# Two-layer trunk with gated FFNs and a three-part token mixer

A Trainium2 kernel in raw Bass, and a series of changes to it. Each change is traced through the code, then its result is given.

Each of two layers runs an FFN, a mixer (gated recurrence, biased attention and short convolution) and a second FFN on a 256 x 1024 activation. The sync queue streams 168 weight units per layer into a six-slot ring `raw`. ScalarE copies each unit to a high part in `wsp[:, slot, 0, :]`, VectorE subtracts that from `raw` to give a low part, and TensorE sums three high/low products in PSUM. In the mixer, VectorE writes exponents into `D`, ScalarE exponentiates them there, and VectorE multiplies them into `KL` and `QL` for seven halving levels and one last step. Orders between engines, and many within one, come from counting semaphores such as `raw_loaded`, `hi_done`, `split_done`, `unit_used`, `exponents`, `decays` and `level_in`.

## The inputs

The reference program's inputs, by name, type and shape:

~~~text
x: float32 [1, 256, 1024]
norm_w: float32 [2, 6, 1024]
ffn1_wg: float32 [2, 1024, 2816]
ffn1_wu: float32 [2, 1024, 2816]
ffn1_wd: float32 [2, 2816, 1024]
mix_w_in: float32 [2, 1024, 3584]
mix_w_out: float32 [2, 1024, 1024]
hg_lb: float32 [2, 512]
hg_norm_w: float32 [2, 128]
conv_w: float32 [2, 3, 256]
ffn2_wg: float32 [2, 1024, 2816]
ffn2_wu: float32 [2, 1024, 2816]
ffn2_wd: float32 [2, 2816, 1024]
rel_bias: float32 [32, 4]
~~~

## The kernel

This version passes the check below. Parts that the changes do not touch are left out, as marked.

~~~python
from contextlib import ExitStack
import math
import concourse.bass as bass
from concourse import mybir
LAYERS, SEQ, DM, DFF = 2, 256, 1024, 2816
P = 128
TILES = SEQ // P
KT = DM // P
HG_HEADS, AT_HEADS, AT_DIM = 4, 4, 64
HG_WIDTH, AT_WIDTH, CV_WIDTH, TAPS = HG_HEADS * P, AT_HEADS * AT_DIM, 256, 3
BUCKETS, MAX_DIST = 32, 1024
EPS = 1e-6
NORMS = 6
FT = DFF // P
RING = 6
HALF = 512
FFN_UNITS = 3 * FT
W_IN_BLOCKS = {"hq": 0, "hf": 4, "hi": 8, "hg": 12, "aq": 16, "ak": 18, "av": 20, "cb": 22, "cc": 24, "ch": 26}
PAIRS = [("hf", 0), ("hf", 2), ("hq", 0), ("hq", 2), ("aq", 0), ("ak", 0), ("av", 0), ("hi", 0), ("hi", 2),
         ("hg", 0), ("hg", 2), ("cc", 0), ("ch", 0), ("cb", 0)]
TOKEN_MAJOR = ("hi", "av")
OUT_ORDER = [4, 5, 6, 7, 0, 1, 2, 3]
NPAIR = len(PAIRS)
MIX_UNITS = 2 * NPAIR + KT
UNITS = 2 * FFN_UNITS + MIX_UNITS
FFN_BASE = [0, FFN_UNITS + MIX_UNITS]
MIX_BASE = FFN_UNITS
LEAD = 5
LEVELS = [64, 32, 16, 8, 4, 2, 1]
NLV = len(LEVELS)
FIRST_LEVEL_STEP = 3
MASKED = -1e30
ACT_STEPS, DVE_STEPS = 34, 266
E_MAX = 1e30
def bucket(dist):
    dist = max(dist, 0)
    exact = BUCKETS // 2
    if dist < exact:
        return dist
    return min(BUCKETS - 1, exact + int(math.log(dist / exact) / math.log(MAX_DIST / exact) * (BUCKETS - exact)))
class Count:
    def __init__(self, semaphore, *rounds):
        self.semaphore, self.rounds, self.n, self.loops = semaphore, rounds, 0, []
    def enter(self, register):
        self.loops.append((register, self.n))
    def leave(self, times):
        each = self.rounds[len(self.loops) - 1]
        _, before = self.loops.pop()
        assert self.n - before == each, (self.n - before, each)
        self.n = before + each * times
    def done(self, instruction):
        instruction.then_inc(self.semaphore, 1)
        self.n += 1
    def wait(self, engine):
        value = self.n
        for (register, _), each in zip(self.loops, self.rounds):
            value = register * each + value
        engine.wait_ge(self.semaphore, value)
def trunk(nc, x_in, norm_w, f1_wg, f1_wu, f1_wd, w_in, w_out, hg_lb, hg_nw, conv_w,
          f2_wg, f2_wu, f2_wd, rel_bias, dist_onehot, out, bias_scratch):
    f32, f32r, u32 = mybir.dt.float32, mybir.dt.float32r, mybir.dt.uint32
    ALU, ACT, AX = mybir.AluOpType, mybir.ActivationFunctionType, mybir.AxisListType
    ffn_w = [(f1_wg, f1_wu, f1_wd), (f2_wg, f2_wu, f2_wd)]
    with ExitStack() as ctx:
        def sb(name, shape, dt=f32):
            return ctx.enter_context(nc.sbuf_tensor(name, shape, dt))
        def sem(name):
            return ctx.enter_context(nc.semaphore(name))
# ... lines 69 to 95 left out
        Q = sb("Q", [P, HG_HEADS, SEQ])
        B = sb("B", [P, HG_HEADS, SEQ])
        K = sb("K", [P, HG_HEADS, SEQ])
        D = sb("D", [P, HG_HEADS, SEQ])
        KL = sb("KL", [P, HG_HEADS, SEQ])
        QL = sb("QL", [P, HALF])
        S = sb("S", [P, HG_HEADS * TILES, P])
        S10 = sb("S10", [P, HG_HEADS, P])
        V = sb("V", [P, TILES, HG_WIDTH])
        G = sb("G", [P, HG_HEADS, SEQ])
        AQ = sb("AQ", [P, 2, SEQ])
        KZ = sb("KZ", [P, AT_HEADS, SEQ])
        AV = sb("AV", [P, TILES, AT_WIDTH])
        PA = sb("PA", [P, AT_HEADS, P])
        PB = sb("PB", [P, AT_HEADS, SEQ])
        PTA = sb("PTA", [P, AT_HEADS, P])
        PTB = sb("PTB", [P, 2, AT_HEADS, P])
        C = sb("C", [P, 2, SEQ])
        U = sb("U", [P, 2, SEQ + 2])
        Y = sb("Y", [P, 2, SEQ])
# ... lines 116 to 124 left out
        Z = ctx.enter_context(nc.psum_tensor("Z", [P, 2, HALF], f32))
        ACC = ctx.enter_context(nc.psum_tensor("ACC", [P, 4, HALF], f32))
        AUX = ctx.enter_context(nc.psum_tensor("AUX", [P, 2, HALF], f32))
        raw_loaded = [sem(f"raw_loaded{i}") for i in range(RING)]
        hi_done, split_done, unit_used = sem("hi_done"), sem("split_done"), sem("unit_used")
        consts_loaded, x_loaded, onehot_loaded = sem("consts_loaded"), sem("x_loaded"), sem("onehot_loaded")
        nw_loaded = [sem(f"nw_loaded{i}") for i in range(3)]
        pool_chain, consts_ready, bias_ready = sem("pool_chain"), sem("consts_ready"), sem("bias_ready")
        brow_ps, brow_sb, scratch_written, hankel_loaded = (
            sem("brow_ps"), sem("brow_sb"), sem("scratch_written"), sem("hankel_loaded"))
        bias_ps, bias_sb, lb_shifted, lb_exp = sem("bias_ps"), sem("bias_sb"), sem("lb_shifted"), sem("lb_exp")
        rs_raw, xn_ready, xpose_done, xhi_done, xlo_done = (
            sem("rs_raw"), sem("xn_ready"), sem("xpose_done"), sem("xhi_done"), sem("xlo_done"))
        acc_ready, x_done = sem("acc_ready"), sem("x_done")
        e_ready, z_free, h_ready = sem("e_ready"), sem("z_free"), sem("h_ready")
        act_chain, dve_chain = sem("act_chain"), sem("dve_chain")
        z_evac, r2_ready, logf_ready = sem("z_evac"), sem("r2_ready"), sem("logf_ready")
        exponents, decays, level_in, level_ps, level_out = (
            sem("exponents"), sem("decays"), sem("level_in"), sem("level_ps"), sem("level_out"))
        qk_ps, logits, probs, pnorm, pT_ps, pT, at_ps = (
            sem("qk_ps"), sem("logits"), sem("probs"), sem("pnorm"), sem("pT_ps"), sem("pT"), sem("at_ps"))
        gate_e, gate_done, conv_in, mix_f, mix_hi, mix_lo = (
            sem("gate_e"), sem("gate_done"), sem("conv_in"), sem("mix_f"), sem("mix_hi"), sem("mix_lo"))
        o_ps, o_sq, ss_ps, o_rs, out_done = sem("o_ps"), sem("o_sq"), sem("ss_ps"), sem("o_rs"), sem("out_done")
        block = ctx.enter_context(nc.Block())
        @block.sync
        def _(sp):
            def load(layer, u, src, more=0, rounds=0, slots=1):
                if u < RING and rounds == 0:
                    sp.wait_ge(split_done, layer * (UNITS + u - RING + 1))
                else:
                    if slots:
                        sp.wait_ge(split_done, layer * UNITS + more + (u - RING + slots))
                sp.dma_start(raw[:, u % RING, :].rearrange("p (k n) -> p k n", n=src.shape[-1]), src)\
                  .then_inc(raw_loaded[u % RING], 16)
            def cols(w, layer, c):
                n = w.shape[2]
                return bass.AP(tensor=w.tensor, offset=sp.snap(layer * (w.shape[1] * n) + c),
                               ap=[[n, P], [P * n, KT], [1, P]])
            def rows(w, layer, r):
                n = w.shape[2]
                return bass.AP(tensor=w.tensor, offset=sp.snap(layer * (w.shape[1] * n) + r * n),
                               ap=[[n, P], [P * n, 1], [1, n]])
            with sp.Fori(0, LAYERS) as layer:
                def ffn(f):
                    wg, wu, wd = ffn_w[f]
                    base = FFN_BASE[f]
                    load(layer, base + 0, cols(wg, layer, 0))
                    load(layer, base + 1, cols(wu, layer, 0))
                    load(layer, base + 2, cols(wg, layer, P))
                    load(layer, base + 3, cols(wu, layer, P))
                    load(layer, base + 4, rows(wd, layer, 0))
                    with sp.Fori(0, (FT - 2) // 2) as j:
                        for i in range(2):
                            at = (base + 5 + 3 * i)
                            load(layer, at, cols(wg, layer, j * (2 * P) + (2 + i) * P), j * RING, 1)
                            load(layer, at + 1, cols(wu, layer, j * (2 * P) + (2 + i) * P), j * RING, 1)
                            load(layer, at + 2, rows(wd, layer, j * (2 * P) + (1 + i) * P), j * RING, 1)
                    load(layer, base + FFN_UNITS - 1, rows(wd, layer, DFF - P))
                ffn(0)
                starts = [(W_IN_BLOCKS[name] + first + c) * P for name, first in PAIRS for c in range(2)]
                starts += [kt * P for kt in OUT_ORDER] + [None]
                for i, start in enumerate(starts[:-1]):
                    load(layer, MIX_BASE + i, cols(w_in, layer, start) if i < 2 * NPAIR else rows(w_out, layer, start),
                         slots=0 if start == 0 else 2 if starts[i + 1] == 0 else 1)
                ffn(1)
            for t in range(TILES):
                sp.wait_ge(x_done, LAYERS * NORMS - TILES + t + 1)
                sp.dma_start(out[0, t * P:(t + 1) * P, :], x[:, t, :]).then_inc(out_done, 16)
            sp.wait_ge(out_done, 16 * TILES)
        @block.gpsimd
        def _(pool):
            chained = [0]
            def link(ins):
                ins.then_inc(pool_chain, 1)
                chained[0] += 1
                pool.wait_ge(pool_chain, chained[0])
            def norm_load(i, layer):
                row = norm_w[bass.ds(layer, 1), i:i + 1, :].rearrange("a b n -> (a b) n")
                pool.dma_start(nw[:, i % 3, :], row.broadcast_to([P, DM])).then_inc(nw_loaded[i % 3], 16)
            link(pool.memset(ident[:, :], 0.0))
            link(pool.affine_select(out=ident[:, :], in_=ident[:, :], compare_op=ALU.not_equal, fill=1.0,
                                    base=0, pattern=[[-1, P]], channel_multiplier=1))
            pool.memset(eps_c[:, :], EPS).then_inc(consts_ready, 1)
            link(pool.memset(flip[:, :], 0.0))
            link(pool.affine_select(out=flip[:, :], in_=flip[:, :], compare_op=ALU.not_equal, fill=1.0,
                                    base=1 - P, pattern=[[1, P]], channel_multiplier=1))
            link(pool.memset(ones[:, :], 1.0))
            link(pool.memset(level_mask[:, :, :], 1.0))
            for n, m in enumerate(LEVELS):
                part = level_mask[:, n, :].rearrange("p (j m) -> p j m", m=m)
                link(pool.affine_select(out=part, in_=part, compare_op=ALU.is_ge, fill=0.0, base=0,
                                        pattern=[[-2 * m, P // (2 * m)], [0, m]], channel_multiplier=1))
                link(pool.affine_select(out=part, in_=part, compare_op=ALU.is_ge, fill=0.0, base=m - 1,
                                        pattern=[[2 * m, P // (2 * m)], [0, m]], channel_multiplier=-1))
            link(pool.memset(keep[:, :, :], 1.0))
            link(pool.memset(keep[:, :, 0:1], 0.0))
            link(pool.memset(KZ[:, :, :], 0.0))
            link(pool.memset(KL[:, :, :], 0.0))
            pool.memset(U[:, :, :], 0.0).then_inc(consts_ready, 1)
            pool.wait_ge(brow_sb, 1)
            pool.dma_start(bias_scratch, brow[:, :]).then_inc(scratch_written, 16)
            pool.wait_ge(scratch_written, 16)
            hankel = bass.AP(tensor=bias_scratch.tensor, offset=0, ap=[[1, P], [3 * P, AT_HEADS], [1, 2 * P]])
            pool.dma_start(S[:, :, :].rearrange("p (h a) b -> p h (a b)", a=2), hankel).then_inc(hankel_loaded, 16)
            pool.wait_ge(bias_sb, 1)
            pool.affine_select(out=bias[:, :, :], in_=bias[:, :, :], compare_op=ALU.is_ge, fill=MASKED, base=P,
                               pattern=[[0, AT_HEADS], [-1, 2 * P]], channel_multiplier=1).then_inc(bias_ready, 1)
            with pool.Fori(0, LAYERS) as layer:
                for i in range(NORMS):
                    j = i - 3
                    back = layer * NORMS + 2 * (j // 2) + 2 if j >= 0 else layer * (NORMS + 2 * (j // 2) + 2)
                    pool.wait_ge(x_done if j % 2 else xn_ready, back)
                    norm_load(i, layer)
            for i in range(3):
                pool.wait_ge(nw_loaded[i], 16 * 2 * LAYERS)
        @block.scalar
        def _(act):
# ... lines 243 to 255 left out
            with act.Fori(0, LAYERS) as layer:
                chain.enter(layer)
                def U_(u, more=0):
                    return layer * UNITS + more + u
                def split(u, more=0, rounds=0):
                    act.wait_ge(raw_loaded[u % RING], (layer * (UNITS // RING) + rounds + (u // RING + 1)) * 16)
                    act.wait_ge(unit_used, layer * UNITS if u < RING else U_(u - RING + 1, more))
                    act.activation(wsp[:, u % RING, 0, :], raw[:, u % RING, :], ACT.Copy).then_inc(hi_done, 1)
                def inverse_rms(src, t, n):
                    chain.done(act.activation(junk, src, ACT.Square, accum_out=st[:, t, 0:1]))
                    chain.wait(act)
                    chain.done(act.activation(st[:, t, 1:2], st[:, t, 0:1], ACT.Ln, bias=eps_c[:, :], scale=1.0 / DM))
                    chain.wait(act)
                    act.activation(st[:, t, 2:3], st[:, t, 1:2], ACT.Exp, scale=-0.5).then_inc(rs_raw, 1)
                def pre(s):
                    for t in range(TILES):
                        act.wait_ge(x_done, layer * NORMS + 2 * s + (0 if s == 0 else t - 1))
                        inverse_rms(x[:, t, :], t, s)
                    for t in range(TILES):
                        for h in range(2):
                            act.wait_ge(xpose_done, layer * 12 + 4 * s + 2 * t + h + 1)
                            act.activation(xT[:, 0, 4 * h:4 * h + 4, t * P:(t + 1) * P],
                                           AUX[:, h, :].rearrange("p (k n) -> p k n", k=4), ACT.Copy)\
                               .then_inc(xhi_done, 1)
                def post(s):
                    for t in range(TILES):
                        if t == 0:
                            act.wait_ge(acc_ready, layer * 3 + s + 1)
                        else:
                            act.wait_ge(unit_used, U_((FFN_UNITS, FFN_BASE[1], UNITS)[s]))
                        inverse_rms(ACC[:, 2 * t:2 * t + 2, :].rearrange("p a b -> p (a b)"), t, s)
                def ffn(f):
                    base = FFN_BASE[f]
                    def gate(g, more=0):
                        used = 3 * g if g else 1
                        act.wait_ge(unit_used, U_(base + used + 1, more))
                        act.activation(ff[g % 2][:, 0:SEQ], Z[:, g % 2, 0:SEQ], ACT.Exp, scale=-1.0)\
                           .then_inc(e_ready, 1)
                    for g in range(2):
                        gate(g)
                        for i in range(3):
                            split(base + LEAD + 3 * g + i)
                    with act.Fori(0, (FT - 4) // 2) as j:
                        for g in range(2, 4):
                            gate(g, j * RING)
                            for i in range(3):
                                split(base + LEAD + 3 * g + i, j * RING, j)
                    last = FT - 2
                    gate(last)
                    split(base + FFN_UNITS - 1)
                    if f == 0:
                        split(base + FFN_UNITS)
                    gate(last + 1)
                    if f == 0:
                        for i in range(1, LEAD):
                            split(base + FFN_UNITS + i)
                def mixer():
                    base = MIX_BASE
                    def evac(p, dst, src):
                        act.activation(dst, src, ACT.Copy).then_inc(z_evac, 1)
                    for q in range(NPAIR + KT // 2):
                        if q < NPAIR:
                            act.wait_ge(unit_used, U_(base + 2 * q + 2))
                            z = Z[:, q % 2, :]
                            name, first = PAIRS[q]
                            two = z.rearrange("p (h t) -> p h t", h=2)
                            if name == "hf":
                                act.activation(K[:, first:first + 2, :], two, ACT.Exp, scale=-1.0).then_inc(z_evac, 1)
                            elif name == "hq":
                                evac(q, Q[:, first:first + 2, :], two)
                            elif name == "aq":
                                evac(q, AQ[:, :, :], two)
# ... lines 328 to 332 left out
                            elif name == "hi":
                                evac(q, V[:, :, first * P:(first + 2) * P], two)
                            elif name == "hg":
                                act.activation(G[:, first:first + 2, :], two, ACT.Exp, scale=-1.0).then_inc(gate_e, 1)
                            elif name == "cc":
                                evac(q, C[:, :, :], two)
# ... lines 339 to 343 left out
                        n = q - FIRST_LEVEL_STEP
                        if 0 <= n <= NLV:
                            act.wait_ge(exponents, layer * (NLV + 1) + n + 1)
                            if n < NLV:
                                v = flat(D).rearrange("p (g q m) -> p g q m", q=2, m=LEVELS[n])
                                chain.done(act.activation(v[:, :, 0, :], v[:, :, 0, :], ACT.Exp, scale=-1.0))
                                act.activation(v[:, :, 1, :], v[:, :, 1, :], ACT.Exp).then_inc(decays, 1)
                            else:
                                chain.done(act.activation(D[:, :, 0:P], D[:, :, 0:P], ACT.Exp, scale=-1.0))
                                act.activation(D[:, :, P:SEQ], B[:, :, P:SEQ], ACT.Exp).then_inc(decays, 1)
# ... lines 354 to 363 left out
                               .then_inc(pT, 1)
                            act.activation(PTB[:, :, :, :].rearrange("p a h t -> p a (h t)"), ACC[:, 2:4, :], ACT.Copy)\
                               .then_inc(pT, 1)
                        if q == 12:
                            act.wait_ge(at_ps, layer + 1)
                            act.activation(mixT[:, 0, 4:6, :], AUX[:, 1, :].rearrange("p (a t) -> p a t", a=2),
                                           ACT.Copy).then_inc(mix_hi, 1)
                        for i in range(2):
                            split(base + LEAD + 2 * q + i)
                        if q == NPAIR - 1:
                            act.wait_ge(mix_f, layer * 2 + 1)
                            act.activation(mixT[:, 0, 6:8, :], Y[:, :, :], ACT.Copy).then_inc(mix_hi, 1)
                            act.wait_ge(o_ps, layer + 1)
                            act.activation(flat(D), AUX[:, :, :].rearrange("p a b -> p (a b)"), ACT.Square)\
                               .then_inc(o_sq, 1)
                        if q == NPAIR:
                            act.wait_ge(ss_ps, layer + 1)
                            chain.done(act.activation(flat(K), Z[:, :, :].rearrange("p a b -> p (a b)"), ACT.Ln,
                                                      bias=eps_c[:, :], scale=1.0 / P))
                            chain.wait(act)
                            act.activation(flat(K), flat(K), ACT.Exp, scale=-0.5).then_inc(o_rs, 1)
                        if q == NPAIR + 1:
                            act.wait_ge(mix_f, layer * 2 + 2)
                            act.activation(mixT[:, 0, 0:4, :], Q[:, :, :], ACT.Copy).then_inc(mix_hi, 1)
                for u in range(LEAD):
                    split(u)
                pre(0)
                ffn(0)
                post(0)
                pre(1)
                mixer()
                post(1)
                pre(2)
                ffn(1)
                post(2)
                chain.leave(LAYERS)
        @block.vector
        def _(dve):
            chain = Count(dve_chain, DVE_STEPS, 8)
            def link(ins):
                chain.done(ins)
                chain.wait(dve)
            dve.wait_ge(brow_ps, 1)
            dve.tensor_copy(brow[:, :], AUX[0:AT_HEADS, 0, 0:3 * P]).then_inc(brow_sb, 1)
            dve.wait_ge(consts_loaded, 48)
            a = [lb_raw[:, l, :] for l in range(LAYERS)]
            mx, e0, e1, tot, rec, s0, s1, cum = [lb_tmp[:, i, :] for i in range(8)]
            link(dve.tensor_tensor(mx, a[0], a[1], ALU.max))
            link(dve.tensor_tensor(e0, a[0], mx, ALU.subtract))
# ... lines 413 to 425 left out
            with dve.Fori(0, LAYERS) as layer:
                chain.enter(layer)
                def U_(u, more=0):
                    return layer * UNITS + more + u
                def split(u, more=0):
                    dve.wait_ge(hi_done, U_(u + 1, more))
                    dve.tensor_tensor(wsp[:, u % RING, 1, :], raw[:, u % RING, :],
                                      wsp[:, u % RING, 0, :].bitcast(f32), ALU.subtract).then_inc(split_done, 1)
                def refine(t, n, factor):
                    dve.wait_ge(rs_raw, layer * 12 + n + 1)
                    v, y = st[:, t, 3:4], st[:, t, 2:3]
                    link(dve.tensor_scalar(v, st[:, t, 0:1], 1.0 / DM, EPS, ALU.mult, ALU.add))
                    link(dve.scalar_tensor_tensor(st[:, t, 4:5], v, y, y, ALU.mult, ALU.mult))
                    link(dve.tensor_scalar(st[:, t, 5:6], st[:, t, 4:5], -0.5 * factor, 1.5 * factor, ALU.mult, ALU.add))
                    link(dve.tensor_tensor(st[:, t, 6:7], st[:, t, 5:6], y, ALU.mult))
                    return st[:, t, 6:7]
                def weights_of(i):
                    dve.wait_ge(nw_loaded[i % 3], (layer * 2 + (i // 3 + 1)) * 16)
                    return nw[:, i % 3, :]
                def pre(s):
                    w = weights_of(2 * s)
                    for t in range(TILES):
                        r = refine(t, 4 * s + t, 1.0)
                        dve.scalar_tensor_tensor(xn[t], x[:, t, :], r, w, ALU.mult, ALU.mult).then_inc(xn_ready, 1)
                    for t in range(TILES):
                        for h in range(2):
                            dve.wait_ge(xhi_done, layer * 12 + 4 * s + 2 * t + h + 1)
                            at = slice(t * P, (t + 1) * P)
                            dve.tensor_tensor(xT[:, 1, 4 * h:4 * h + 4, at],
                                              AUX[:, h, :].rearrange("p (k n) -> p k n", k=4),
                                              xT[:, 0, 4 * h:4 * h + 4, at].bitcast(f32), ALU.subtract)\
                               .then_inc(xlo_done, 1)
                def post(s, factor):
                    w = weights_of(2 * s + 1)
                    for t in range(TILES):
                        r = refine(t, 4 * s + 2 + t, factor)
                        link(dve.scalar_tensor_tensor(tmp[t], ACC[:, 2 * t:2 * t + 2, :].rearrange("p a b -> p (a b)"),
                                                      r, w, ALU.mult, ALU.mult))
                        dve.tensor_tensor(x[:, t, :], x[:, t, :], tmp[t], ALU.add).then_inc(x_done, 1)
                def ffn(f):
                    base = FFN_BASE[f]
                    def hidden(g, more=0, rounds=0):
                        dve.wait_ge(e_ready, layer * (2 * FT) + rounds + (FT * f + g + 1))
                        e, h = ff[g % 2][:, 0:SEQ], ff[g % 2][:, SEQ:2 * SEQ]
                        link(dve.tensor_scalar(e, e, 1.0, None, ALU.add))
                        link(dve.reciprocal(e, e))
                        link(dve.tensor_tensor(e, Z[:, g % 2, 0:SEQ], e, ALU.mult))
                        chain.done(dve.tensor_tensor(h, Z[:, g % 2, SEQ:2 * SEQ], e, ALU.mult))
                        chain.wait(dve)
                        if g >= 2:
                            dve.wait_ge(unit_used, U_(base + 4 + 3 * (g - 2) + 1, more))
                        dve.tensor_copy(hT[:, g % 2, 0, :], h).then_inc(z_free, 1)
                        dve.wait_ge(z_free, layer * (2 * FT) + rounds + (FT * f + g + 1))
                        dve.tensor_tensor(hT[:, g % 2, 1, :], h, hT[:, g % 2, 0, :].bitcast(f32), ALU.subtract)\
                           .then_inc(h_ready, 1)
                    for g in range(2):
                        hidden(g)
                        for i in range(3):
                            split(base + LEAD + 3 * g + i)
                    with dve.Fori(0, (FT - 4) // 2) as j:
                        chain.enter(j)
                        for g in range(2, 4):
                            hidden(g, j * RING, j * 2)
                            for i in range(3):
                                split(base + LEAD + 3 * g + i, j * RING)
                        chain.leave((FT - 4) // 2)
                    last = FT - 2
                    hidden(last)
                    split(base + FFN_UNITS - 1)
                    if f == 0:
                        split(base + FFN_UNITS)
                    hidden(last + 1)
                    if f == 0:
                        for i in range(1, LEAD):
                            split(base + FFN_UNITS + i)
                def mixer():
                    base = MIX_BASE
                    z_of = lambda q: Z[:, q % 2, :].rearrange("p (h t) -> p h t", h=2)
                    link(dve.memset(S[:, :, :], 0.0))
                    for q in range(NPAIR + KT // 2):
                        if q == 1:
                            dve.wait_ge(z_evac, layer * 10 + 2)
                            link(dve.tensor_scalar(flat(D), flat(K), E_MAX, 1.0, ALU.min, ALU.add))
                            link(dve.reciprocal(flat(B), flat(D)))
                            for h in range(HG_HEADS):
                                ins = dve.tensor_scalar(D[:, h, :], B[:, h, :], lb[:, HG_HEADS + h:HG_HEADS + h + 1],
                                                        None, ALU.mult)
                                if h < HG_HEADS - 1:
                                    chain.done(ins)
                            ins.then_inc(r2_ready, 1)
                            dve.wait_ge(r2_ready, layer + 1)
                            link(dve.scalar_tensor_tensor(flat(K), flat(K), E_MAX, flat(D), ALU.min, ALU.mult))
                        if q == 2:
                            dve.wait_ge(logf_ready, layer * HG_HEADS + HG_HEADS)
                            link(dve.tensor_tensor_scan(flat(B), keep[:, :, :].rearrange("p g t -> p (g t)"), flat(B),
                                                        0.0, ALU.mult, ALU.add))
                        n = q - FIRST_LEVEL_STEP
                        if 1 <= n <= NLV:
                            dve.wait_ge(level_in, layer * (NLV + 1) + n)
                        if 0 <= n < NLV:
                            m = LEVELS[n]
                            v = flat(B).rearrange("p (g n) -> p g n", n=2 * m)
                            o = flat(D).rearrange("p (g n) -> p g n", n=2 * m)
                            dve.tensor_tensor(o, v, v[:, :, m - 1:m].broadcast_to([P, 512 // m, 2 * m]),
                                              ALU.subtract).then_inc(exponents, 1)
                        if n == NLV:
                            dve.tensor_tensor(D[:, :, 0:P], B[:, :, 0:P],
                                              B[:, :, P - 1:P].broadcast_to([P, HG_HEADS, P]), ALU.subtract)\
                               .then_inc(exponents, 1)
                        for i in range(2):
                            split(base + LEAD + 2 * q + i)
                        if 0 <= n <= NLV:
                            dve.wait_ge(decays, layer * (NLV + 1) + n + 1)
                            dve.wait_ge(z_evac, layer * 10 + 4)
                            if n:
                                dve.wait_ge(level_ps, layer * (NLV + 2) + n)
                            if n < NLV:
                                by = lambda t: flat(t).rearrange("p (g q m) -> p g q m", q=2, m=LEVELS[n])
                                chain.done(dve.tensor_tensor(by(KL)[:, :, 0, :], by(K)[:, :, 0, :], by(D)[:, :, 0, :],
                                                             ALU.mult))
                                dve.tensor_tensor(QL[:, :].rearrange("p (g m) -> p g m", m=LEVELS[n]),
                                                  by(Q)[:, :, 1, :], by(D)[:, :, 1, :], ALU.mult).then_inc(level_in, 1)
                            else:
                                chain.done(dve.tensor_tensor(KL[:, :, 0:P], K[:, :, 0:P], D[:, :, 0:P], ALU.mult))
                                dve.tensor_tensor(QL[:, :].rearrange("p (g m) -> p g m", m=P),
                                                  Q[:, :, P:SEQ], D[:, :, P:SEQ], ALU.mult).then_inc(level_in, 1)
                        c = n - 1
                        if 0 <= c <= NLV + 1:
                            dve.wait_ge(level_ps, layer * (NLV + 2) + c + 1)
                            if c:
                                dve.wait_ge(level_out, layer * (NLV + 2) + c)
                            if c < NLV:
                                m = LEVELS[c]
                                into = S[:, :, :].rearrange("p g (j q m) -> p g j q m", q=2, m=m)[:, :, :, 1, :]
# ... lines 560 to 562 left out
                                dve.copy_predicated(into, mask, ACC[:, c % 2, :].rearrange(
                                    "p (g j m) -> p g j m", g=8, m=m)).then_inc(level_out, 1)
                            elif c == NLV:
                                dve.tensor_copy(S10[:, :, :], ACC[:, NLV % 2, :].rearrange("p (h t) -> p h t", h=4))\
                                   .then_inc(level_out, 1)
                            else:
                                mask = ident[:, :].bitcast(u32).rearrange("p (g t) -> p g t", g=1).broadcast_to([P, 8, P])
                                dve.memset(spare[:, :], 0.0)
                                dve.copy_predicated(S[:, :, :], mask, ACC[:, 0:2, :].rearrange(
                                    "p a (g t) -> p (a g) t", t=P)).then_inc(level_out, 1)
                        if q == 6:
# ... lines 574 to 583 left out
                            link(dve.reduce_max(smax[:, 4:8], PB[:, :, :], AX.X))
                            dve.tensor_scalar(snmax[:, :], smax[:, :], -1.0, None, ALU.mult).then_inc(logits, 1)
                        if q == 8:
                            dve.wait_ge(probs, layer * 8 + 8)
# ... lines 588 to 590 left out
                            dve.tensor_tensor(PB[:, :, :], PB[:, :, :], srec[:, 4:8].rearrange(
                                "p (h a) -> p h a", a=1).broadcast_to([P, 4, SEQ]), ALU.mult).then_inc(pnorm, 1)
                        if q < NPAIR and PAIRS[q][0] == "hg":
                            i = PAIRS[q][1]
                            dve.wait_ge(gate_e, layer * 2 + i // 2 + 1)
# ... lines 596 to 649 left out
        def _(pe):
# ... lines 651 to 658 left out
            PRODUCTS = ((0, 0), (0, 1), (1, 0))
            with pe.Fori(0, LAYERS) as layer:
                def U_(u, more=0):
                    return layer * UNITS + more + u
                def feature_major(dst, u, more=0):
                    pe.wait_ge(split_done, U_(u + 1, more))
                    for k in range(KT):
                        for a, b in PRODUCTS:
                            ins = pe.matmul(dst, wsp[:, u % RING, a, k * P:(k + 1) * P], xT[:, b, k, :],
                                            start=(k == 0 and a + b == 0), stop=(k == KT - 1 and a == 1))
                    ins.then_inc(unit_used, 1)
                def token_major(dst, u):
                    pe.wait_ge(split_done, U_(u + 2))
                    s = u % RING
                    for t in range(TILES):
                        for k in range(KT):
                            for a, b in PRODUCTS:
                                ins = pe.matmul(dst[:, t * SEQ:(t + 1) * SEQ].rearrange("p (c n) -> p c n", c=2),
                                                xT[:, b, k, t * P:(t + 1) * P],
                                                wsp[:, s:s + 2, a, k * P:(k + 1) * P],
                                                start=(k == 0 and a + b == 0), stop=(k == KT - 1 and a == 1))
                    ins.then_inc(unit_used, 2)
                def down(left, u, first, last, more=0):
                    pe.wait_ge(split_done, U_(u + 1, more))
                    for t in range(TILES):
                        for a, b in PRODUCTS:
                            for h in range(2):
                                ins = pe.matmul(ACC[:, 2 * t + h, :], left[:, b, t * P:(t + 1) * P],
                                                wsp[:, u % RING, a, h * HALF:(h + 1) * HALF],
                                                start=(first and a + b == 0), stop=(last and a == 1))
                        if last and t == 0:
                            ins.then_inc(acc_ready, 1)
                    ins.then_inc(unit_used, 1)
                def pre(s):
                    for t in range(TILES):
                        pe.wait_ge(xn_ready, layer * NORMS + 2 * s + t + 1)
                        for h in range(2):
                            if t:
                                pe.wait_ge(xlo_done, layer * 12 + 4 * s + h + 1)
                            for k in range(4):
                                ins = pe.transpose(AUX[:, h, k * P:(k + 1) * P],
                                                   xn[t][:, (4 * h + k) * P:(4 * h + k + 1) * P], ident[:, :])
                            ins.then_inc(xpose_done, 1)
                    pe.wait_ge(xlo_done, layer * 12 + 4 * s + 4)
                def ffn(f):
                    base = FFN_BASE[f]
                    def gate_up(g, more=0, rounds=0):
                        u = base + (3 * g - 1 if g else 0)
                        if g >= 2:
                            pe.wait_ge(z_free, layer * (2 * FT) + rounds + (FT * f + g - 1))
                        feature_major(Z[:, g % 2, 0:SEQ], u, more)
                        feature_major(Z[:, g % 2, SEQ:2 * SEQ], u + 1, more)
                    def down_of(g, more=0, rounds=0, first=False, last=False):
                        pe.wait_ge(h_ready, layer * (2 * FT) + rounds + (FT * f + g + 1))
                        down(hT[:, g % 2], base + (4 + 3 * g if g < FT - 1 else FFN_UNITS - 1), first, last, more)
                    gate_up(0)
                    gate_up(1)
                    down_of(0, first=True)
                    with pe.Fori(0, (FT - 2) // 2) as j:
                        for g in range(2, 4):
                            gate_up(g, j * RING, j * 2)
                            down_of(g - 1, j * RING, j * 2)
                    down_of(FT - 1, last=True)
                def mixer():
                    base = MIX_BASE
                    for q in range(NPAIR):
# ... lines 725 to 737 left out
                        if 0 <= n <= NLV:
                            pe.wait_ge(level_in, layer * (NLV + 1) + n + 1)
                            if n >= 2:
                                pe.wait_ge(level_out, layer * (NLV + 2) + n - 1)
                            w = P // 2 if n < NLV else P
                            for i in range(HALF // w):
# ... lines 744 to 747 left out
                        if n == NLV + 1:
                            pe.wait_ge(level_out, layer * (NLV + 2) + n)
                            for i in range(8):
                                ins = pe.matmul(ACC[:, i // 4, i % 4 * P:(i % 4 + 1) * P], flat(K)[:, i * P:(i + 1) * P],
# ... lines 752 to 770 left out
                        if q == 11:
# ... lines 772 to 779 left out
                            ins.then_inc(at_ps, 1)
                    pe.wait_ge(level_out, layer * (NLV + 2) + NLV + 2)
                    pe.wait_ge(mix_lo, layer * 3 + 1)
                    pe.wait_ge(z_evac, layer * 10 + 9)
# ... lines 784 to 807 left out
INPUTS = ["x", "norm_w", "ffn1_wg", "ffn1_wu", "ffn1_wd", "mix_w_in", "mix_w_out", "hg_lb", "hg_norm_w", "conv_w",
          "ffn2_wg", "ffn2_wu", "ffn2_wd", "rel_bias"]
def kernel(**inputs):
# ... lines 811 to 818 left out
    args = [nc.dram_tensor(n, a.shape, f32, kind="ExternalInput").ap() for n, a in arrays.items()]
    out = nc.dram_tensor("out_0", (1, SEQ, DM), f32, kind="ExternalOutput").ap()
    scratch = nc.dram_tensor("bias_scratch", (AT_HEADS, 3 * P), f32, kind="Internal").ap()
# ... lines 822 to 825 left out
~~~

## The check

Each version is built for the chip and then run in the instruction-level simulator with its race detector on. The run must end, and the outputs must be finite and agree with the reference within bounds. A version can fail by a data race (a PSUM bank conflict among them), a semaphore race, a deadlock, NaN or inf, wrong values, a read of memory that it has not written, or a refusal by the build. The simulator fills memory that was never written with NaN and refuses most reads of bytes that still belong to an earlier tile.

## Change 1, to the kernel above

~~~diff
--- before.py
+++ after.py
@@ -153,8 +153,7 @@
                 if u < RING and rounds == 0:
                     sp.wait_ge(split_done, layer * (UNITS + u - RING + 1))
                 else:
-                    if slots:
-                        sp.wait_ge(split_done, layer * UNITS + more + (u - RING + slots))
+                    sp.wait_ge(split_done, layer * UNITS + more + (u - RING + 1))
                 sp.dma_start(raw[:, u % RING, :].rearrange("p (k n) -> p k n", n=src.shape[-1]), src)\
                   .then_inc(raw_loaded[u % RING], 16)
             def cols(w, layer, c):
@@ -385,6 +384,8 @@
                         if q == NPAIR + 1:
                             act.wait_ge(mix_f, layer * 2 + 2)
                             act.activation(mixT[:, 0, 0:4, :], Q[:, :, :], ACT.Copy).then_inc(mix_hi, 1)
+                        for i in range(2):
+                            split(base + LEAD + 2 * q + i)
                 for u in range(LEAD):
                     split(u)
                 pre(0)
@@ -520,8 +521,6 @@
                             link(dve.tensor_tensor_scan(flat(B), keep[:, :, :].rearrange("p g t -> p (g t)"), flat(B),
                                                         0.0, ALU.mult, ALU.add))
                         n = q - FIRST_LEVEL_STEP
-                        if 1 <= n <= NLV:
-                            dve.wait_ge(level_in, layer * (NLV + 1) + n)
                         if 0 <= n < NLV:
                             m = LEVELS[n]
                             v = flat(B).rearrange("p (g n) -> p g n", n=2 * m)
~~~

The change makes `load` wait on `split_done` for one unit whatever `slots` says, adds a two-unit `split` loop at the end of each `q` step of act's `mixer`, and drops dve's `level_in` wait. Two things are to be checked: whether act's `split` calls keep `hi_done`, `raw` and `wsp` in step with the unit numbering, and whether `D` is rewritten only after the previous level's products have read it.

In act's `mixer`, `split(base + LEAD + 2 * q + i)` already stands in the middle of each `q` step, and the added loop makes the same calls at the end. With `base` 66 and `LEAD` 5, step `q` = 0 splits units 71, 72, 71, 72. Both calls for 71 write `wsp[:, 5, 0, :]`. Both wait for `raw_loaded[5]` at 12 * 16 = 192 and for `unit_used` at 66 in layer 0. These values were met before the first copy, the copy of unit 72 between the two waits for nothing that depends on it, and no line between them waits on `hi_done`, so the second write of slot 5 has no semaphore ordering it behind the first. That is a data race on `wsp`.

The duplicates also break the count: `hi_done` reaches 74 with the second copy of 71, and dve's split of unit 73 waits for just 74. That follows the racing write.

For `D`, the dropped `level_in` wait first matters at dve's `q` = 4. dve's `q` = 3 step waits on `decays`, which act raises in its own step 3. The `wsp` race in step 0 is met first.

Verdict: it fails with a data race.

Result: the version failed with a data race.

~~~text
RaceCondition: Single-core race (core 0)
WRITE(wsp) without proper synchronization with prior op WRITE(wsp) which is Activation instruction #128, but this WRITE is only synchronized with Activation instructions through #126.
Prior Instruction I-945 : ACT Activation wait:S[unit_used]>=R[Activation_tmp_887] out=[dt.float32r@wsp_set+10240:[[12288, 128], [1, 1024]]] in=[dt.float32@raw_set+5120:[[6144, 128], [1, 1024]], 0, 1, 0] func=ActivationFunctionType.Copy  update:S[hi_done]++1
Current Instruction I-957 : ACT Activation wait:S[unit_used]>=R[Activation_tmp_887] out=[dt.float32r@wsp_set+10240:[[12288, 128], [1, 1024]]] in=[dt.float32@raw_set+5120:[[6144, 128], [1, 1024]], 0, 1, 0] func=ActivationFunctionType.Copy  update:S[hi_done]++1
~~~

## Change 2, to the kernel above

~~~diff
--- before.py
+++ after.py
@@ -149,12 +149,11 @@
         block = ctx.enter_context(nc.Block())
         @block.sync
         def _(sp):
-            def load(layer, u, src, more=0, rounds=0, slots=1):
+            def load(layer, u, src, more=0, rounds=0):
                 if u < RING and rounds == 0:
                     sp.wait_ge(split_done, layer * (UNITS + u - RING + 1))
                 else:
-                    if slots:
-                        sp.wait_ge(split_done, layer * UNITS + more + (u - RING + slots))
+                    sp.wait_ge(split_done, layer * UNITS + more + (u - RING + 1))
                 sp.dma_start(raw[:, u % RING, :].rearrange("p (k n) -> p k n", n=src.shape[-1]), src)\
                   .then_inc(raw_loaded[u % RING], 16)
             def cols(w, layer, c):
@@ -182,11 +181,14 @@
                             load(layer, at + 2, rows(wd, layer, j * (2 * P) + (1 + i) * P), j * RING, 1)
                     load(layer, base + FFN_UNITS - 1, rows(wd, layer, DFF - P))
                 ffn(0)
-                starts = [(W_IN_BLOCKS[name] + first + c) * P for name, first in PAIRS for c in range(2)]
-                starts += [kt * P for kt in OUT_ORDER] + [None]
-                for i, start in enumerate(starts[:-1]):
-                    load(layer, MIX_BASE + i, cols(w_in, layer, start) if i < 2 * NPAIR else rows(w_out, layer, start),
-                         slots=0 if start == 0 else 2 if starts[i + 1] == 0 else 1)
+                u = MIX_BASE
+                for name, first in PAIRS:
+                    for c in range(2):
+                        load(layer, u, cols(w_in, layer, (W_IN_BLOCKS[name] + first + c) * P))
+                        u += 1
+                for kt in OUT_ORDER:
+                    load(layer, u, rows(w_out, layer, kt * P))
+                    u += 1
                 ffn(1)
             for t in range(TILES):
                 sp.wait_ge(x_done, LAYERS * NORMS - TILES + t + 1)
~~~

The change removes the `slots` argument, so each mixer weight load waits on `split_done` for its own ring slot, and replaces the `starts` list with two plain loops. Two things are to be checked: whether each `split_done` threshold means that the old contents of `raw[:, u % RING, :]` have been read, and whether `u` pairs every block of `PAIRS` and `OUT_ORDER` with the unit its consumers expect.

`load` writes `raw[:, u % RING, :]`, whose previous tenant is unit u - 6. The threshold `layer * UNITS + more + (u - RING + 1)` counts the splits through that unit. dve's `split` raises `split_done` once per unit, with the instruction that reads `raw`, after `hi_done` has reached u + 1, so act's copy has read the slot too. Only four waits differ. Units 69 and 97 waited for 65 and 93 and now wait for 64 and 92; units 70 and 98 waited for nothing and now wait for 65 and 93. Every load therefore waits for its own slot, and none waits for a unit later than u - 6.

`u` starts at `MIX_BASE` = 66. Fourteen entries of `PAIRS` with two values of `c` take units 66 to 93, and eight entries of `OUT_ORDER` take 94 to 101. `ffn(1)` starts at 102. Pair q holds units 66 + 2q and 67 + 2q, matching act's wait `U_(base + 2 * q + 2)` before it uses `PAIRS[q]`. The removed list ran through the same blocks in the same order and changed from `cols` to `rows` at 28.

Verdict: it passes the check.

Result: the version passed the check.

## Change 3, on top of change 2

~~~diff
--- before.py
+++ after.py
@@ -157,13 +157,10 @@
                 sp.dma_start(raw[:, u % RING, :].rearrange("p (k n) -> p k n", n=src.shape[-1]), src)\
                   .then_inc(raw_loaded[u % RING], 16)
             def cols(w, layer, c):
-                n = w.shape[2]
-                return bass.AP(tensor=w.tensor, offset=sp.snap(layer * (w.shape[1] * n) + c),
-                               ap=[[n, P], [P * n, KT], [1, P]])
+                return w[bass.ds(layer, 1), :, bass.ds(c, P)].rearrange("a (k p) n -> p (a k) n", p=P)
             def rows(w, layer, r):
-                n = w.shape[2]
-                return bass.AP(tensor=w.tensor, offset=sp.snap(layer * (w.shape[1] * n) + r * n),
-                               ap=[[n, P], [P * n, 1], [1, n]])
+                return w[bass.ds(layer, 1), bass.ds(r, P), :]\
+                    .rearrange("a p n -> p a n")
             with sp.Fori(0, LAYERS) as layer:
                 def ffn(f):
                     wg, wu, wd = ffn_w[f]
~~~

The change builds the weight access patterns in `cols` and `rows` by slicing with `bass.ds` and `rearrange` instead of a hand-written `bass.AP` with an `sp.snap` offset. Two things are to be checked: whether the rearranged dimensions give the element order and shape that `load` writes into `raw`, and whether the offsets from `layer` and `j` resolve to the right address at every iteration.

In `cols`, the slice has shape [1, 1024, 128], and `"a (k p) n -> p (a k) n"` with p = 128 makes it [128, 8, 128]. Row index k * 128 + p gives p a step of n, k a step of 128 * n and the last dim a step of 1, which are the steps of the hand-written pattern. In `rows`, `"a p n -> p a n"` gives [128, 1, n]. `load` views `raw` with `n=src.shape[-1]`: 8 blocks of 128 for `cols`, one run of 1024 for `rows`. Shape and element order both match, and `feature_major` still finds block k at `k * P:(k + 1) * P`.

`bass.ds(layer, 1)` on the first axis adds layer * `w.shape[1]` * n, the term that was written out before. `c` adds columns and `r` adds r * n. `norm_load` already slices `norm_w` by `bass.ds(layer, 1)`. In the ten-trip loop the largest column start is 9 * 256 + 3 * 128 = 2688, ending at 2816 = `DFF`; the largest row start is 9 * 256 + 256 = 2560. All slices stay inside the tensor, and the waits in `load` do not depend on the pattern.

Verdict: it passes the check.

Result: the version passed the check.

## Change 4, on top of change 2

~~~diff
--- before.py
+++ after.py
@@ -522,8 +522,6 @@
                             link(dve.tensor_tensor_scan(flat(B), keep[:, :, :].rearrange("p g t -> p (g t)"), flat(B),
                                                         0.0, ALU.mult, ALU.add))
                         n = q - FIRST_LEVEL_STEP
-                        if 1 <= n <= NLV:
-                            dve.wait_ge(level_in, layer * (NLV + 1) + n)
                         if 0 <= n < NLV:
                             m = LEVELS[n]
                             v = flat(B).rearrange("p (g n) -> p g n", n=2 * m)
~~~

The change removes dve's wait on `level_in` ahead of the subtraction that writes each level's exponents into `D`. Two things are to be checked: whether the previous level's `KL` and `QL` products have finished reading `D` before that subtraction overwrites it, and whether act's `exponents` wait alone orders its own writes to `D`, including `D[:, :, P:SEQ]` at the last step, after those reads.

At `q` = 3 (n = 0, m = 64) dve multiplies `by(K)[:, :, 0, :]` by `by(D)[:, :, 0, :]` into `KL`, reading eight runs of 64 columns of `D`. That product ends in `chain.done`, which counts on `dve_chain` without waiting. The `QL` product reads the other half and raises `level_in` to 1. At `q` = 4 (n = 1, m = 32) the subtraction writes all 1024 columns of `D`. The deleted line held it for `level_in` at 1. The step's waits on `decays`, `z_evac` and `level_ps` stand below the subtraction. The Trainium skill's page on VectorE: DVE Perf Modes calls the drain between two Vector instructions a start-to-start gap and not a data-visibility fence. The write of `D` is thus unordered against the `KL` product's read: a data race.

act's `Exp` at level n waits for `exponents` at n + 1, raised by that same subtraction, so it proves that the subtraction ended. At n = 7 act also writes `D[:, :, P:SEQ]`, which dve's last subtraction does not touch, under the same signal. The fault at n = 1 comes first.

Verdict: it fails with a data race.

Result: the version failed with a data race.

~~~text
RaceCondition: Single-core race (core 0)
WRITE(D) without proper synchronization with prior op READ(D) which is DVE instruction #278, but this WRITE is only synchronized with DVE instructions through #275.
Prior Instruction I-2012 : DVE TensorTensor wait:S[z_evac]>=R[DVE_tmp_2009] out=[dt.float32@KL_set:[[1024, 128], [128, 8], [1, 64]]] in=[dt.float32@K_set:[[1024, 128], [128, 8], [1, 64]], dt.float32@D_set:[[1024, 128], [128, 8], [1, 64]]] op=AluOpType.mult  update:S[dve_chain]++1
Current Instruction I-2014 : DVE TensorTensor out=[dt.float32@D_set:[[1024, 128], [1, 1024]]] in=[dt.float32@B_set:[[1024, 128], [1, 1024]], dt.float32@B_set+31:[[1024, 128], [64, 16], [0, 64]]] op=AluOpType.subtract  update:S[exponents]++1
~~~

## Change 5, to the kernel above

~~~diff
--- before.py
+++ after.py
@@ -520,8 +520,6 @@
                             link(dve.tensor_tensor_scan(flat(B), keep[:, :, :].rearrange("p g t -> p (g t)"), flat(B),
                                                         0.0, ALU.mult, ALU.add))
                         n = q - FIRST_LEVEL_STEP
-                        if 1 <= n <= NLV:
-                            dve.wait_ge(level_in, layer * (NLV + 1) + n)
                         if 0 <= n < NLV:
                             m = LEVELS[n]
                             v = flat(B).rearrange("p (g n) -> p g n", n=2 * m)
~~~

The change deletes the `level_in` wait that dve's `mixer` makes before it computes the next exponents from `B` into `D`. Two things are to be checked: whether act's `Exp` writes to `D`, released by `exponents`, come after dve's reads of `D` for the previous level, and whether dve's own write to `D` is ordered behind its earlier `KL` and `QL` products without that wait.

act's `Exp` on `D` at level n waits for `exponents` at `layer * (NLV + 1) + n + 1`. The one increment per level is attached to dve's subtraction, so act writes after that subtraction has written.

On dve, level 0 runs at `q` = 3. The `KL` product reads `by(D)[:, :, 0, :]` and is only counted by `chain.done`; the `QL` product reads `by(D)[:, :, 1, :]` and raises `level_in` from 0 to 1. In step `q` = 4 the tests for `q == 1` and `q == 2` fail, n is 1, and the subtraction with m = 32 overwrites the whole of `flat(D)`. The deleted wait asked for `level_in` at 1 at exactly this point, and the waits on `decays` and `level_ps` come further down the step. Position on dve's queue does not show that the read has ended. The subtraction may write `D` with the `KL` product's read not known to have ended. This is a data race on `D`.

Verdict: it fails with a data race.

Result: the version failed with a data race.

~~~text
RaceCondition: Single-core race (core 0)
WRITE(D) without proper synchronization with prior op READ(D) which is DVE instruction #278, but this WRITE is only synchronized with DVE instructions through #275.
Prior Instruction I-2006 : DVE TensorTensor wait:S[z_evac]>=R[DVE_tmp_2003] out=[dt.float32@KL_set:[[1024, 128], [128, 8], [1, 64]]] in=[dt.float32@K_set:[[1024, 128], [128, 8], [1, 64]], dt.float32@D_set:[[1024, 128], [128, 8], [1, 64]]] op=AluOpType.mult  update:S[dve_chain]++1
Current Instruction I-2008 : DVE TensorTensor out=[dt.float32@D_set:[[1024, 128], [1, 1024]]] in=[dt.float32@B_set:[[1024, 128], [1, 1024]], dt.float32@B_set+31:[[1024, 128], [64, 16], [0, 64]]] op=AluOpType.subtract  update:S[exponents]++1
~~~
